# A change to a kernel

A Trainium2 kernel in raw Bass. Each change is traced through the code before it is run; then its result is given, and at the end why.

## The inputs

From the reference program:

~~~python
D_MODEL = 1024
BATCH = 1
SEQ = 256
DEPTH = 1
D_MIX = D_MODEL
D_LRU = D_MIX // 2
D_ATTN = D_MIX - D_LRU
N_LRU_BLOCKS = 8
LRU_BLOCK = D_LRU // N_LRU_BLOCKS
CONV_WIDTH = 4
LRU_C = 8.0
N_HEADS = 8
HEAD_DIM = D_ATTN // N_HEADS
MOBA_BLOCK = 256
MOBA_TOPK = 3
Q_CHUNK = 32
REL_BUCKETS = 32
REL_MAX_DIST = 128
N_GROUPS = 4
EXPERTS_PER_GROUP = 8
N_EXPERTS = N_GROUPS * EXPERTS_PER_GROUP
EXPERT_TOPK = 2
D_EXPERT = 256
MOE_ROWS = 128
LN_EPS = 1e-5
DEEPNORM_ALPHA = (2.0 * DEPTH) ** 0.25
DEEPNORM_BETA = (8.0 * DEPTH) ** -0.25
N_MOD = 6
D_IN_PROJ = 2 * D_LRU + 3 * D_ATTN
DEPTH_2 = 4
N_MIXERS = 3
N_SUB = 3
NORM_EPS = 1e-6
D_FF = 2816
MACARON_W = 0.5
N_A = (DEPTH_2 + 2) // 3
N_B = (DEPTH_2 + 1) // 3
N_C = DEPTH_2 // 3
N_A_VRES = max(N_A - 1, 0)
RW_HEAD = 64
RW_HEADS = D_MODEL // RW_HEAD
RW_DECAY_LORA = max(32, int(round(1.8 * D_MODEL ** 0.5 / 32)) * 32)
RW_AAA_LORA = max(32, int(round(1.8 * D_MODEL ** 0.5 / 32)) * 32)
RW_GN_EPS = 64e-5
MB_GROUPS = 8
def setup_inputs(seed=0):
    out = dict(first_inputs(seed))
    for name, value in second_inputs(seed + 1).items():
        if name != "x":
            out[name + "_2"] = value
    return out
def setup_inputs(seed=0):
    import zlib
    import numpy as np
    out = dict(_drawn_inputs(seed))
    spreads = {}
    factors = {'b_ada': 3.141,
     'conv_b': 7.651,
     'w_gate_a': 2.778,
     'b_gate_a': 8.0,
     'b_gate_x': 8.0,
     'norm_lru_g': 8.0,
     'norm_attn_g': 8.0,
     'b_router_group': 8.0,
     'b_router_expert': 26.595,
     'rw_w1_2': 8.0,
     'rw_w2_2': 8.0,
     'rw_a0_2': 6.151,
     'rw_k_k_2': 3.685,
     'rw_k_a_2': 3.339,
     'rw_ln_w_2': 5.434,
     'rw_ln_b_2': 8.0,
     'rw_v0_2': 64.0,
     'rw_v1_2': 21.52,
     'mb_conv_b_2': 7.457,
     'mb_D_2': 3.614,
     'mb_norm_g_2': 4.056,
     'sw_q_norm_2': 8.0,
     'sw_k_norm_2': 8.0,
     'sw_sinks_2': 64.0,
     'rw_v2_2': 8.0}
    for name, (base, spread) in spreads.items():
        noise = np.random.default_rng([zlib.crc32(name.encode()), seed]).standard_normal(out[name].shape)
        drawn = base * np.exp(spread * noise) if base else spread * noise
        out[name] = jnp.asarray(drawn.astype(out[name].dtype))
    for name, factor in factors.items():
        out[name] = (out[name] * factor).astype(out[name].dtype)
    return out
~~~

## The kernel

This version passes the check below. Parts that the changes do not touch are left out, as marked.

~~~python
from contextlib import ExitStack
import numpy as np
import concourse.bass as bass
from concourse import mybir
P = 128
SEQ = 256
D = 1024
KC = D // P
D_LRU, D_ATTN = 512, 512
HEADS_A, HEAD = 8, 64
REL_BUCKETS, REL_MAX_DIST = 32, 128
N_GROUPS, PER_GROUP = 4, 8
# ... lines 13 to 21 left out
MB_INNER, MB_GROUPS, MB_STATE, MB_HEADS = 2 * D, 8, 128, 32
# ... lines 23 to 96 left out
    place, fill, last = {}, [], {}
# ... lines 98 to 111 left out
    rows, at = [], 0
    for u in range(len(fill)):
        rows.append(None if u in repeated else at)
# ... lines 115 to 179 left out
    place, at = {}, 0
# ... lines 181 to 188 left out
        at, n = place[name]
# ... lines 190 to 214 left out
    at, n = place["router_b"]
# ... lines 216 to 222 left out
    place, at = {}, 0
# ... lines 224 to 231 left out
        at, n = place[name]
# ... lines 233 to 268 left out
        self.sem = nc.semaphore(name).__enter__()
        self.before = 0
        self.made = 0
    def count(self, n):
        self.made += n
        return n
    def at(self, k):
        return self.before + k
# ... lines 277 to 280 left out
        self.rows, _ = stream_rows(place, fill)
# ... lines 282 to 284 left out
        at = nc.sbuf_base
# ... lines 286 to 288 left out
        at = nc.sbuf_base
        self.bufs = sb("bufs", [P, 10, 2048])
# ... lines 291 to 295 left out
        at = nc.sbuf_base
# ... lines 297 to 305 left out
        self.by_token = sb("by_token", [P, 8])
# ... lines 307 to 309 left out
        self.state = sb("state", [P, 2, 512])
        self.narrow = self.state[:, 0, :].rearrange("p (b t) -> p b t", b=2)
        self.psum = nc.alloc_psum_tensor("banks", [P, 8, 512], F32)
# ... lines 313 to 324 left out
        at, n = const_plan()[0][name]
        return self.consts[:, at:at + n]
    def load_const(self, sync, name, dst):
        at, n = const_plan()[0][name]
# ... lines 329 to 332 left out
        at, n = column_plan()[0][name]
        return self.cols[:, at:at + n]
    def event(self, name):
        if name not in self.names:
            self.names[name] = Event(self.nc, name)
        return self.names[name]
# ... lines 339 to 360 left out
        unit, at, n, _ = self.place[key]
# ... lines 362 to 383 left out
    unit, at, n, _ = core.place[key]
# ... lines 385 to 392 left out
    unit, at, n, _ = core.place[key]
# ... lines 394 to 396 left out
def weight_parts(core, b, key, slots, kcs=KC):
    unit, at, n, _ = core.place[key]
# ... lines 399 to 404 left out
def project_split(core, pe, b, key, slots, x, out, done, kcs=KC):
# ... lines 406 to 410 left out
        last = three_products(pe, out, [part[:, k, :] for part in w], [part[:, k, :] for part in x], k == 0, k == kcs - 1)
    core.used(pe, key, last, done)
def project_first_pair(core, pe, keys, slots, x, bank, arrived, done, kcs=KC, per=1):
# ... lines 414 to 430 left out
def chain(core, eng, name):
    s = core.event(f"{name}_step")
    def link(instruction):
        instruction.then_inc(s.sem, s.count(1))
        eng.wait_ge(s.sem, s.made)
        return instruction
    return link
# ... lines 438 to 440 left out
        def _(sync):
            s = core.event("stored")
            sync.dma_start(out.rearrange("(c p) t -> p c t", p=P), core.x[:]).then_inc(s.sem, s.count(16))
            sync.wait_ge(s.sem, s.at(16))
# ... lines 445 to 456 left out
        self.core, self.c_row = core, core.bufs[:, 3, D:2 * D]
# ... lines 458 to 469 left out
        at = 4 * LATER_HALVES[i // 4] + i % 4
# ... lines 471 to 477 left out
        core, part = self.core, slice(at, at + KC)
# ... lines 479 to 483 left out
    rows = [core.bufs[:, 1 + q, :] for q in range(2)]
# ... lines 485 to 512 left out
        def _(act):
            act.wait_ge(c_loaded.sem, c_loaded.at(16))
            act.activation(c_row, c_row, ACT.Silu).then_inc(silu_ready.sem, silu_ready.count(1))
            act.wait_ge(consts_loaded.sem, consts_loaded.at(16))
            act.activation(core.zeros[:].rearrange("p (a t) -> p a t", t=P), core.const("zeros").unsqueeze(1).to_broadcast([P, 4, P]), ACT.Copy)
            center_on_scalar(core, act, cent, squares, centered, squared)
            root_of_tokens(core, act)
            for h in range(HEADS_A):
                act.wait_ge(distances.sem, distances.at(h + 1))
                act.activation(rows[h // 4][:, (h % 4) * 512:(h % 4 + 1) * 512], bank(h), ACT.Copy)\
                    .then_inc(copied.sem, copied.count(1))
        @block.gpsimd
        def _(pool):
            pair_sums(core, pool, squares, squared, core.event("x_paired"), per=2)
# ... lines 527 to 569 left out
def pair_sums(core, pool, squares, squared, paired, per=1, offset=0, pairs=KC // 2):
# ... lines 571 to 574 left out
def token_sums(core, pe, rows, bank, arrived, summed, n=KC, per=1, first=0):
# ... lines 576 to 596 left out
        last = pe.matmul(core.psum[:, bank, 0:SEQ], core.const("ones"), rows[:, c, :], start=(c == 0), stop=(c == KC - 1))
    last.then_inc(summed.sem, summed.count(1))
def spread_tokens(core, pe, column, bank, spread, at=0):
    for t in range(2):
        last = pe.matmul(core.psum[:, bank, at + t * P:at + (t + 1) * P],
                         core.by_token[:, column + t:column + t + 1].to_broadcast([P, P]), core.const("ident"),
                         start=True, stop=True)
# ... lines 604 to 606 left out
        at = t * heads + 2 * c
        last = pe.matmul(core.psum[:, bank, at:at + 2], rows[:, c, t * P:(t + 1) * P], core.const("heads")[:, 0:P:HEAD], start=True, stop=True)
# ... lines 609 to 616 left out
def root_of_tokens(core, act, turn=0, n=2):
# ... lines 618 to 620 left out
def inverse_root_of_tokens(core, dve, bank, count, eps, turn=0, n=2):
# ... lines 622 to 627 left out
    def __init__(self, core, kind, squares, bank, eps=NORM_EPS, turn=0):
        self.core, self.kind, self.squares, self.bank, self.eps, self.turn = core, kind, squares, bank, eps, turn
# ... lines 630 to 635 left out
        core = self.core
# ... lines 637 to 671 left out
def center_stage(core, cent, squares, gain, shift, dst, mean_bank, pre=None, then=None, next_bank=6, before=None, beside=None):
# ... lines 673 to 675 left out
        after = NextNorm(core, then, squares, next_bank, turn=1) if then else None
        center_paired = core.event("center_paired")
        @block.tensor
        def _(pe):
            inverse = core.event("inverse")
            token_sums(core, pe, squares[:, 0:KC:2, :], 4, center_paired, summed, n=KC // 2)
            pe.wait_ge(inverse.sem, inverse.at(1))
            spread_tokens(core, pe, 2, ROOT_BANK, spread)
            if after:
                after.on_tensor(pe)
        @block.scalar
        def _(act):
            center_on_scalar(core, act, cent, squares, centered, squared)
            root_of_tokens(core, act)
            for c in range(KC):
                apply_shift(core, act, dst, cent, shift, c, shifted)
                if c and then == "root":
                    after.square(act, c - 1)
            if then == "root":
                after.square(act, KC - 1)
                root_of_tokens(core, act, turn=1)
        @block.gpsimd
        def _(pool):
            if beside:
                beside(pool)
            pair_sums(core, pool, squares, squared, center_paired, per=2)
            if after:
                after.on_gpsimd(pool)
# ... lines 704 to 724 left out
        def _(pool):
            later.load(pool, LATER_SUMS["output"][0:4])
        @block.tensor
        def _(pe):
            inverse = core.event("inverse")
            token_sums(core, pe, squares, 4, squared, summed, n=n)
            token_sums(core, pe, squares, 6, squared, summed, n=n, first=n)
            pe.wait_ge(inverse.sem, inverse.at(1))
            for q in range(2):
                spread_tokens(core, pe, 2 + 2 * q, ROOT_BANK, spread, at=q * SEQ)
        @block.scalar
        def _(act):
            for c in range(KC):
                act.activation(squares[:, c, :], rows[:, c, :], ACT.Square).then_inc(squared.sem, squared.count(1))
            root_of_tokens(core, act, n=4)
        @block.vector
        def _(dve):
            for number in LATER_SUMS["pair_norm"]:
                later.sum(dve, number)
            dve.wait_ge(summed.sem, summed.at(2))
            inverse_root_of_tokens(core, dve, 4, float(n * P), LN_EPS, n=4)
            dve.wait_ge(spread.sem, spread.at(2))
            for c in range(KC):
                dve.scalar_tensor_tensor(rows[:, c, :], rows[:, c, :], gains[c // n][:, c % n:c % n + 1],
                                         core.psum[:, ROOT_BANK, (c // n) * SEQ:(c // n + 1) * SEQ], ALU.mult, ALU.mult)
    core.end_stage()
def glu_stage(core, key, n, src, residual, ada=None, shift=None, early=0, pre=None, then=None, next_key=None, ahead=None):
    nc = core.nc
    unit0 = core.place[(key, 0)][0]
    work = core.bufs[:, 8, :]
# ... lines 755 to 759 left out
    after = NextNorm(core, then, core.buf(6), 0) if then else None
# ... lines 761 to 798 left out
        def _(sync):
            if ranges:
                sync.dma_start(c_row, core.c_rows[1:2, :].to_broadcast([P, D])).then_inc(c_loaded.sem, c_loaded.count(16))
            core.load_ahead(sync, (key, n - 1))
# ... lines 803 to 957 left out
            def _(pool):
                after.on_gpsimd(pool)
# ... lines 960 to 1087 left out
    core.split_early = len(ahead[0]) if ahead else 0
# ... lines 1089 to 1114 left out
        def _(pool):
            pool.wait_ge(rows_stored.sem, rows_stored.made)
            later.load(pool, LATER_SUMS["recurrence"])
        @block.sync
        def _(sync):
            core.load_ahead(sync, None, SLOTS - 1)
            sync.wait_ge(u_low.sem, u_low.at(KC))
            core.load_ahead(sync, ("gate_x", 0))
# ... lines 1123 to 1200 left out
def lru_stage(core, xc, y_act, out, r, i, a, th, u, bias, later):
    lam, s = core.col("lam"), core.small
    neg, pos, e, t, z, sp, c8, nc8 = (s[:, 4 * k:4 * k + 4] for k in range(8))
    with core.nc.Block() as block:
        gate_sums, sigmoids, small_exp, small_in, rates, decays, roots, root_in = (
# ... lines 1206 to 1209 left out
        def _(sync):
            for t in range(2):
                for h in range(HEADS_A):
                    src = bass.AP(core.scratch.tensor, h * 2 * SEQ + (SEQ - 1) - t * P, [[HEADS_A * 2 * SEQ - 1, P], [1, SEQ]])
                    sync.dma_start(bias[:, h, t, :], src).then_inc(read.sem, read.count(16))
            sync.wait_ge(read.sem, read.at(16 * 16))
        @block.tensor
        def _(pe):
            for g, key in enumerate(("gate_a", "gate_x")):
                w = core.weights(pe, (key, 0)).rearrange("p (c m) -> p c m", c=4)
                for c in range(4):
                    last = pe.matmul(bank(g)[:, c, :], w[:, c, :], xc[:, c, :], start=True, stop=True)
                core.used(pe, (key, 0), last, gate_sums)
# ... lines 1223 to 1261 left out
def attention_stage(core, heads, q, k, v, bias, out, s_buf, p_buf, pt_buf, sinks=None, beside=None):
# ... lines 1263 to 1266 left out
    with core.nc.Block() as block:
        scored, maxed, exped, normed, turned, turned_sb, attended, stored = (
# ... lines 1269 to 1271 left out
            def _(pool):
                beside(pool)
# ... lines 1274 to 1333 left out
        def _(act):
# ... lines 1335 to 1344 left out
            def turned_copy(h):
                act.wait_ge(turned.sem, turned.at(h + 1))
                if h >= 2:
                    act.wait_ge(attended.sem, attended.at(h - 1))
                act.activation(pt_buf(h), bank(1, h), ACT.Copy).then_inc(turned_sb.sem, turned_sb.count(1))
# ... lines 1350 to 1365 left out
    after = NextNorm(core, "mean", None, 6)
# ... lines 1367 to 1372 left out
        def _(pool):
            later.load(pool, LATER_SUMS["output"][4:11])
            later.load(pool, LATER_SUMS["center"])
        @block.sync
        def _(sync):
            core.load_ahead(sync, ("w_out", KC - 1))
        @block.tensor
        def _(pe):
            project_first_pair(core, pe, keys[0:2], w_slots, (high, low), core.psum[:, 0, :], u_low, projected, per=2)
            for b in range(2, KC):
                project_split(core, pe, b, keys[b], w_slots, (high, low), y[:, b, :], projected)
            after.on_tensor(pe)
        @block.scalar
        def _(act):
            for c in range(0, KC, 2):
                act.activation(high[:, c:c + 2, :], merged[:, c:c + 2, :], ACT.Copy).then_inc(u_high.sem, u_high.count(1))
                if c in (0, 2):
                    weight_high(core, act, c // 2, keys[c // 2], w_slots, projected)
            for b in range(2, KC):
                weight_high(core, act, b, keys[b], w_slots, projected)
# ... lines 1393 to 1414 left out
def output_stage(core, key, n, rows, high, low, slots, residual, pre, next_key=None):
    y = core.psum[:, 0:4, :].rearrange("p b (c t) -> p (b c) t", t=SEQ)
    after = NextNorm(core, "root", core.buf(9), 4)
# ... lines 1418 to 1421 left out
    with core.nc.Block() as block:
# ... lines 1423 to 1426 left out
        def _(sync):
            core.load_ahead(sync, keys[-1])
        @block.tensor
        def _(pe):
            project_first_pair(core, pe, keys[0:2], slots, (high, low), core.psum[:, 0, :], u_low, projected, kcs=n, per=2)
            for b in range(2, KC):
                project_split(core, pe, b, keys[b], slots, (high, low), y[:, b, :], projected, kcs=n)
            after.on_tensor(pe)
# ... lines 1435 to 1448 left out
        def _(pool):
            after.on_gpsimd(pool)
        @block.vector
        def _(dve):
# ... lines 1453 to 1462 left out
            for b in range(next_early):
                dve.wait_ge(w_high.sem, w_high.at(KC + b + 1))
                dve.tensor_tensor(w_split[:, b, 1, :], piece(b), w_split[:, b, 0, :].bitcast(F32), ALU.subtract).then_inc(w_low.sem, 1)
# ... lines 1466 to 1471 left out
def moe_stage(core, u, residual, gate):
# ... lines 1473 to 1479 left out
    at = 2 * n
# ... lines 1481 to 1509 left out
    turned = lambda j: core.psum[:, 2 + (j + 1) % 2, 0:SEQ]
# ... lines 1511 to 1513 left out
    after = NextNorm(core, "mean", None, 0)
# ... lines 1515 to 1531 left out
    with nc.Block() as block:
# ... lines 1533 to 1543 left out
        def _(sync):
            core.load_ahead(sync, ("router", 0))
            sync.dma_start(gate_c_row, core.c_rows[0:1, :].to_broadcast([P, D])).then_inc(c_loaded.sem, c_loaded.count(16))
            sync.dma_start(c_row, core.c_rows[1:2, :].to_broadcast([P, D])).then_inc(c_loaded.sem, c_loaded.count(16))
            core.load_ahead(sync, None, unit0 + N_EXPERTS)
            sync.wait_ge(index_ready.sem, index_ready.at(1))
            core.group_base = sync.value_load(core.group_index[0:1, 0:1], min_val=0, max_val=G - 1) * E + core.rows[unit0]
            core.load_ahead(sync, ("moe", units - 1))
        @block.tensor
        def _(pe):
# ... lines 1554 to 1560 left out
            def weight(number, j, b, columns):
# ... lines 1562 to 1677 left out
        def _(act):
# ... lines 1679 to 1685 left out
            def hidden_high(j):
# ... lines 1687 to 1689 left out
                act.activation(h_split[:, j % 2, 0, :], turned(j), ACT.Copy).then_inc(h_high.sem, h_high.count(1))
# ... lines 1691 to 1736 left out
            act.activation(ge, ge, ACT.Exp).then_inc(softened.sem, softened.count(1))
# ... lines 1738 to 1740 left out
            act.activation(ed, ed, ACT.Exp).then_inc(softened.sem, softened.count(1))
# ... lines 1742 to 1774 left out
        def _(pool):
            for i in range(2 * WINDOWS - 2):
                pool.wait_ge(y_scaled.sem, y_scaled.at(i + 1))
                rows = core.x[:, 4 * (i % 2):4 * (i % 2) + 4, :].rearrange("p c t -> p (c t)")
                pool.tensor_tensor(rows, rows, scaled_y, ALU.add).then_inc(x_added.sem, x_added.count(1))
        @block.vector
        def _(dve):
# ... lines 1782 to 1827 left out
            dve.tensor_tensor(ge, lg, bc(gtop, G), ALU.subtract).then_inc(soft_in.sem, soft_in.count(1))
# ... lines 1829 to 1852 left out
            dve.tensor_tensor(ed, m2, m1, ALU.subtract).then_inc(soft_in.sem, soft_in.count(1))
# ... lines 1854 to 1897 left out
def first_block(core, x_in):
# ... lines 1899 to 1908 left out
    bias = core.buf(8, 2).rearrange("p (h a) t -> p h a t", h=HEADS_A)
    lru_stage(core, xc, y_act, lru_out, core.spare[:].rearrange("p (c t) -> p c t", t=SEQ), core.buf(6)[:, 0:4, :], core.buf(6)[:, 4:8, :],
              core.buf(4)[:, 0:4, :], core.buf(4)[:, 4:8, :], bias, later)
    rows = lambda x, h: x[HEAD * (h % 2):HEAD * (h % 2) + HEAD, h // 2, :]
# ... lines 1913 to 1936 left out
    center_stage(core, core.buf(1), core.buf(2), core.gain, sh2, u, 7, before=shift_sums)
    moe_stage(core, u, residual(g2), g2)
    center_stage(core, core.buf(0), core.buf(1), core.col("ln2_g"), core.col("ln2_b"), core.x, 0, first_gain, "root")
def window_projection_stage(core, rows, shift, qk, v_tok, squares, gains):
# ... lines 1941 to 1943 left out
    with core.nc.Block() as block:
# ... lines 1945 to 1947 left out
        heads = 24
# ... lines 1949 to 1957 left out
        def _(sync):
            core.load_ahead(sync, ("sw_v", 0))
            core.load_const(sync, "band", core.bufs[:, 7, D:D + 2 * SEQ])
        @block.tensor
        def _(pe):
# ... lines 1963 to 1983 left out
            for c in range(12):
                spread_by_token(core, pe, spread_bank(c), values, c, heads).then_inc(spread.sem, spread.count(1))
# ... lines 1986 to 2044 left out
    rows = lambda x, c, h: x[HEAD * (h % 2):HEAD * (h % 2) + HEAD, c, :]
# ... lines 2046 to 2055 left out
def rwkv_wide_stage(core, n, h, dx, xs, outs, narrow_inputs, shift):
# ... lines 2057 to 2065 left out
    with core.nc.Block() as block:
# ... lines 2067 to 2074 left out
        def _(sync):
            core.load_ahead(sync, keys[-1])
        @block.gpsimd
        def _(pool):
            for c in range(KC):
                pool.wait_ge(shifted.sem, shifted.at(c + 1))
                pool.tensor_tensor(dx[:, c, 1:], h[:, c, :SEQ - 1], h[:, c, 1:], ALU.subtract)
                pool.tensor_scalar(dx[:, c, 0:1], h[:, c, 0:1], -1.0, None, ALU.mult)\
                    .then_inc(dx_ready.sem, dx_ready.count(1))
# ... lines 2084 to 2158 left out
        def _(dve):
# ... lines 2160 to 2169 left out
            def low_pair(job, q):
                dve.wait_ge(x_high.sem, x_high.at(KC + 4 * (job - 1) + q + 1))
                dve.tensor_tensor(lows[job][:, 2 * q:2 * q + 2, :], xs(job)[:, 2 * q:2 * q + 2, :],
                                  highs[job][:, 2 * q:2 * q + 2, :].bitcast(F32), ALU.subtract).then_inc(x_low.sem, x_low.count(1))
# ... lines 2174 to 2217 left out
        at = RW_HEADS - 2 - 2 * c
        last = pe.matmul(out, slide[:, at:at + RW_HEADS], x[:, c, :], start=(c == 0), stop=(c == KC - 1))
# ... lines 2220 to 2223 left out
        last = pe.matmul(out[base:base + HEAD, c * SEQ:(c + 1) * SEQ],
                         core.const("ident")[0:RW_HEADS, h:h + 1].to_broadcast([RW_HEADS, HEAD]), by_head, start=True, stop=True)
    return last
def rwkv_scale_stage(core, n, h, dx, x_w, x_g, x_a, r, k, v, lw, a, g):
# ... lines 2228 to 2236 left out
    rate = -float(np.exp(-0.5))
# ... lines 2238 to 2241 left out
        sig = {x: core.event(x) for x in names}
# ... lines 2243 to 2250 left out
        def _(sync):
            core.load_ahead(sync, None, core.place[(f"g2{n}", 1)][0] + SLOTS - 1)
            if n == 0:
                sync.wait_ge(sig["v_first_stored"].sem, sig["v_first_stored"].made)
        @block.gpsimd
        def _(pool):
            pool.memset(narrow[32:HEAD, 1, :], 0.0)
            made(pool.memset(narrow[HEAD:P, 1, :], 0.0), "padded")
# ... lines 2259 to 2419 left out
def rwkv_chunk_stage(core, r, k, v, a, b, squares, wides, tails, rest, centering):
# ... lines 2421 to 2432 left out
    state = core.state[:, 0, :].rearrange("p (c m) -> p c m", m=HEAD)
# ... lines 2434 to 2453 left out
    with core.nc.Block() as block:
# ... lines 2455 to 2458 left out
        sig = {x: core.event(x) for x in names}
# ... lines 2460 to 2464 left out
        def _(pe):
# ... lines 2466 to 2487 left out
            def turn_k_and_b(n, g):
                if n:
                    wait(pe, "y_sb", through(n - 1, g))
                    wait(pe, "state_sb", through(n - 1, g))
# ... lines 2492 to 2504 left out
            def products_with_k(n, g, part):
                if part == 0:
                    wait(pe, "turned_sb", through(n, g))
# ... lines 2508 to 2655 left out
        def _(act):
            def copy(out, src, waited, count, signal):
# ... lines 2658 to 2684 left out
            def y_copies(n):
                for g in both:
                    here = lambda x: x[:, 4 * g:4 * g + 4, n * P:(n + 1) * P]
                    y = banks(g)[:, 0, :].rearrange("p (c t) -> p c t", c=4)
                    wait(act, "y_sums", through(n, g))
# ... lines 2690 to 2711 left out
        def _(pool):
            for n in range(2):
                for level in range(1, LEVELS):
                    for g in both:
                        if level == 1:
                            wait(pool, "ab_sb", through(n, g))
                        if n or level > 1:
                            wait(pool, "level_x", level_through(n, g, level) - 2)
                        done(pool.tensor_tensor(masked[g], ab_[g], above[:, level, :].unsqueeze(1).to_broadcast([P, 8, HALF]), ALU.mult),
                             "level_mask")
        @block.vector
        def _(dve):
# ... lines 2724 to 2746 left out
            def k_copies(n, part):
                for g in both:
                    wait(dve, "k_products", 4 * n + 2 * part + g + 1)
                    heads = slice(4 * part, 4 * part + 4)
# ... lines 2751 to 2775 left out
            def states():
                for g in both:
                    wait(dve, "state_sums", g + 1)
# ... lines 2779 to 2783 left out
                for g in both:
                    wait(dve, "state_sb", g + 1)
# ... lines 2786 to 2789 left out
            done(dve.scalar_tensor_tensor(centering, core.const("heads"), -1.0 / HEAD, ident, ALU.mult, ALU.add), "padded")
# ... lines 2791 to 2818 left out
def rwkv_norm_stage(core, n, y, cent, squares, bonus, g, out, loads):
    values = core.small[:, 256:256 + 2 * RW_HEADS]
    pair = lambda x, q: x[:, 2 * q:2 * q + 2, :]
    with core.nc.Block() as block:
# ... lines 2823 to 2827 left out
        def _(sync):
            core.load_ahead(sync, None, loads)
        @block.tensor
        def _(pe):
            for c in range(KC):
                last = sums_by_token(core, pe, squares, c, 5, RW_HEADS)
            last.then_inc(summed.sem, summed.count(1))
            pe.wait_ge(inverse.sem, inverse.at(1))
            for c in range(KC):
                spread_by_token(core, pe, root_bank(c), values, c, RW_HEADS).then_inc(spread.sem, spread.count(1))
        @block.scalar
        def _(act):
            def with_bias(q):
                for c in (2 * q, 2 * q + 1):
                    last = act.activation(bonus[:, c, :], bonus[:, c, :], ACT.Identity, bias=core.col(f"ln_b{n}")[:, c:c + 1])
                last.then_inc(bonus_ready.sem, bonus_ready.count(1))
            with_bias(0)
            act.wait_ge(scaled.sem, scaled.at(1))
            act.activation(values, values, ACT.Sqrt).then_inc(rooted.sem, rooted.count(1))
            for q in range(1, KC // 2):
                with_bias(q)
# ... lines 2849 to 2869 left out
def rwkv(core, i):
# ... lines 2871 to 2878 left out
    rwkv_chunk_stage(core, r, k, v, core.buf(0), a, core.buf(2), idle, [tail[:, q * 2048:(q + 1) * 2048] for q in range(2)],
                     [core.bufs[:, 1, 0:1024], core.bufs[:, 1, 1024:2048], core.spare[:]], core.small[:, 512:512 + P])
# ... lines 2881 to 2883 left out
def mamba_projection_stage(core, rows, shift, z, xbc, raw, dt_raw):
# ... lines 2885 to 2889 left out
    with core.nc.Block() as block:
# ... lines 2891 to 2895 left out
        def _(sync):
            core.load_ahead(sync, ("mb_in", 2 * pairs))
        @block.tensor
        def _(pe):
# ... lines 2900 to 2908 left out
            for part in range(2):
                for k in range(KC):
                    last = pe.matmul(core.psum[0:MB_HEADS, 7, 0:SEQ], w[:, k, :], u[part][:, k, :].bitcast(F32),
# ... lines 2912 to 2914 left out
        def _(act):
# ... lines 2916 to 2918 left out
            def first_taps(q):
                act.wait_ge(evacuated.sem, evacuated.at(z_pairs + q + 1))
                for c in (2 * q, 2 * q + 1):
                    e = act.activation(xbc[:, c, :], raws[q % 3][:, c % 2, 0:SEQ], ACT.Identity,
                                       bias=core.col("mb_conv_b")[:, c:c + 1], scale=core.col("mb_conv_w")[:, c:c + 1])
# ... lines 2924 to 2951 left out
        def _(dve):
            link = chain(core, dve, "dve")
# ... lines 2954 to 2980 left out
                    else:
                        taps(q, 2)
                        taps(q, 3)
# ... lines 2984 to 2998 stand in the diff
            for n, (src, dst, ck, q) in enumerate(groups):
                if n >= 7:
                    pe.wait_ge(turned_sb.sem, turned_sb.at(n - 6))
# ... lines 3002 to 3009 stand in the diff
        def _(act):
            act.wait_ge(exp_in.sem, exp_in.at(1))
            act.activation(a_neg, core.col("mb_A_log")[0:H, :], ACT.Exp)
            act.activation(e, e, ACT.Exp).then_inc(exped.sem, exped.count(1))
            act.wait_ge(acum_ready.sem, acum_ready.at(1))
            act.activation(decay[:, 0:P], acum[:, 0:P], ACT.Exp, bias=acum[:, P - 1:P], scale=-1.0)\
                .then_inc(decay_ready.sem, decay_ready.count(1))
            for n, (src, dst, ck, q) in enumerate(groups):
                act.wait_ge(turned.sem, turned.at(n + 1))
                act.activation(dst[:, ck, 4 * q * P:4 * (q + 1) * P], core.psum[:, n % 7, :], ACT.Copy)\
                    .then_inc(turned_sb.sem, turned_sb.count(1))
        @block.vector
        def _(dve):
            link = chain(core, dve, "dve")
            link(dve.tensor_scalar(dt_raw, dt_raw, core.col("mb_dt_bias")[0:H, :], None, ALU.add))
            link(dve.tensor_scalar(pos, dt_raw, 0.0, None, ALU.max))
            dve.scalar_tensor_tensor(e, dt_raw, -1.0, dt_raw, ALU.mult, ALU.min).then_inc(exp_in.sem, exp_in.count(1))
            dve.wait_ge(exped.sem, exped.at(1))
            log1p_series(dve, link, dt, e, t, s)
            link(dve.tensor_tensor(dt, dt, pos, ALU.add))
            link(dve.tensor_scalar(t, dt, a_neg, -1.0, ALU.mult, ALU.mult))
            for ck in range(2):
# ... lines 3032 to 3048 stand in the diff
    upto = core.const("causal")[:, P:2 * P]
    values = core.small[:, 256:256 + 2 * MB_GROUPS]
    with core.nc.Block() as block:
        gated, squared, summed, scaled, rooted, inverse, spread = (
# ... lines 3053 to 3059 stand in the diff
        def _(pe):
            def pairs_and_rows(g):
                if g:
                    pe.wait_ge(sig["cb_sb"].sem, sig["cb_sb"].at(g))
                for a in range(2):
                    now = slice(a * P, (a + 1) * P)
                    last = pe.matmul(core.psum[:, 0, now], b[:, g, now], c_[:, g, now], start=True, stop=True)
                last.then_inc(sig["cb_sums"].sem, sig["cb_sums"].count(1))
                if g >= 2:
                    pe.wait_ge(sig["diffs"].sem, sig["diffs"].at(g - 1))
                    pe.wait_ge(sig["rows_exp"].sem, sig["rows_exp"].at(g - 1))
                for h in range(4):
                    last = pe.matmul(rows[g % 2][:, h, :, :], core.const("ident")[0:H, 4 * g + h:4 * g + h + 1].to_broadcast([H, P]), acum,
                                     start=True, stop=True)
                last.then_inc(sig["row_sums"].sem, sig["row_sums"].count(1))
            def square_sums(g):
                pe.wait_ge(squared.sem, squared.at(g + 1))
                for t in range(2):
                    for c in (2 * g, 2 * g + 1):
                        last = pe.matmul(core.psum[:, 5, t * MB_GROUPS + g:t * MB_GROUPS + g + 1], z[:, c, t * P:(t + 1) * P],
                                         core.const("ones")[:, 0:1], start=(c == 2 * g), stop=(c == 2 * g + 1))
                return last
            def state_sums(g):
                pe.wait_ge(sig["xw_sb"].sem, sig["xw_sb"].at(g + 1))
                if g:
                    pe.wait_ge(sig["state_sb"].sem, sig["state_sb"].at(g))
                pe.matmul(core.psum[:, 3, 0:4 * HEAD], b_tok[:, 0, g * P:(g + 1) * P], xw, start=True, stop=True)\
                    .then_inc(sig["state_sums"].sem, sig["state_sums"].count(1))
            pairs_and_rows(0)
            state_sums(0)
            pairs_and_rows(1)
# ... lines 3091 to 3096 stand in the diff
                if g:
                    pe.wait_ge(sig["y_sb"].sem, sig["y_sb"].at(g))
                for h in range(4):
                    base = HEAD * (h % 2)
# ... lines 3101 to 3107 stand in the diff
                if g + 2 < MB_GROUPS:
                    pairs_and_rows(g + 2)
                if g:
                    square_sums(g - 1)
            square_sums(MB_GROUPS - 1).then_inc(summed.sem, summed.count(1))
            pe.wait_ge(inverse.sem, inverse.at(1))
            for g in range(MB_GROUPS):
                for t in range(2):
                    at = t * MB_GROUPS + g
                    last = pe.matmul(spread_bank(g)[:, t * P:(t + 1) * P], values[:, at:at + 1].to_broadcast([P, P]), core.const("ident"),
                                     start=True, stop=True)
                last.then_inc(spread.sem, spread.count(1))
        @block.scalar
        def _(act):
            def square(g):
# ... lines 3123 to 3135 stand in the diff
                    act.wait_ge(sig["y_sums"].sem, sig["y_sums"].at(g))
                act.activation(state, core.psum[:, 3, 0:4 * HEAD], ACT.Copy)\
                    .then_inc(sig["state_sb"].sem, sig["state_sb"].count(1))
            decays(0)
            row_exps(0)
            state_copy(0)
            for g in range(MB_GROUPS):
                if g + 1 < MB_GROUPS:
                    decays(g + 1)
                    row_exps(g + 1)
                    state_copy(g + 1)
# ... lines 3147 to 3174 stand in the diff
            def row_parts(g):
# ... lines 3176 to 3199 stand in the diff
                    last = dve.scalar_tensor_tensor(x[:, 2 * g + c, :], x[:, 2 * g + c, :], core.col("mb_D")[:, 2 * g + c:2 * g + c + 1],
                                                    y[:, c, :], ALU.mult, ALU.add)
                last.then_inc(sig["y_sb"].sem, sig["y_sb"].count(1))
# ... lines 3203 to 3210 stand in the diff
            dve.wait_ge(rooted.sem, rooted.at(1))
            dve.reciprocal(values, values).then_inc(inverse.sem, inverse.count(1))
            for c in range(2 * MB_GROUPS):
# ... lines 3214 to 3217 left out
def mamba(core, i):
    u, z, x = core.buf(0), core.buf(1, 2), core.buf(3, 2)
    xbc = core.buf(3, 4)
    b, c_ = core.buf(5), core.buf(6)
    x_tok = core.bufs[:, 7:9, :]
# ... lines 3223 to 3231 stand in the diff
EARLY_RANGES = 4
def adaln_gain(core, dve, link, i, sub):
    scale = core.mod[:, (3 * sub + 1) * KC:(3 * sub + 2) * KC]
    g = core.col(f"norm_g{i}")[:, sub * KC:(sub + 1) * KC]
    if sub < 2:
        made = (slice(0, EARLY_RANGES * KC), slice(EARLY_RANGES * KC, 9 * KC))[sub]
# ... lines 3238 to 3241 left out
def layer_ffn(core, i, s, early, next_key=None, ahead=None):
    sub = 2 * s
    shift, gate = (core.mod[:, (3 * sub + v) * KC:(3 * sub + v + 1) * KC] for v in (0, 2))
    last = i + 1 == DEPTH_2 and s == 1
# ... lines 3246 to 3256 left out
    layer_ffn(core, i, 0, early=2 if i else 0, ahead=([(first, 0), (first, 1)], core.weight_slots(8)[0:2]))
    (rwkv, mamba, window_attention)[i % 3](core, i)
    layer_ffn(core, i, 1, early=0 if i % 3 == 1 else 3, next_key=f"ffn{i + 1}0" if i + 1 < DEPTH_2 else None)
def build(nc, place, fill, parts, stream, ada, c_rows, cols, consts, rel_bias, x_in, out):
    core = Core(nc, stream, cols, consts, place, fill)
    core.rel_bias, core.ada = rel_bias, ada
    core.c_rows = c_rows
    core.scratch = nc.dram_tensor("bias_rows", (P, HEADS_A, 2 * SEQ), F32, kind="Internal").ap()
    core.v_first = nc.dram_tensor("v_first", (P, KC, SEQ), F32, kind="Internal").ap()
# ... lines 3266 to 3276 left out
    rows, count = stream_rows(place, fill)
    stream = np.zeros((count, P, UNIT), np.float32)
    weights = weight_arrays(inp)
    for key, (unit, at, n, _) in place.items():
# ... lines 3281 to 3298 left out
~~~

## The check

Each version is built for the chip and then run in the instruction-level simulator with its race detector on. The run must end, and the outputs must be finite and agree with the reference within bounds. A version can fail by a data race, a semaphore race, a deadlock, NaN or inf, wrong values, a read of memory that it has not written, or a refusal by the build. The simulator fills memory that was never written with NaN and refuses most reads of bytes that still belong to an earlier tile. The race detector takes semaphore waits and drains, with what follows from them, as order. Queue order serves between TensorE's matmuls and transposes, except in the row-tile case below; on another engine it does not order a compute instruction's write after an earlier compute instruction's read, whatever the distance. It also counts as data races, when nothing orders them, two engines on one PSUM bank and 32-partition quadrant, reads included; two matmuls from different row tiles of one tiling mode into one bank and quadrant; and two Pool instructions in which different Q7 cores both read or both write the same 16 partitions, the cores being counted from each operand's start partition. A wait on an engine's compute instruction covers its earlier compute instructions. Most reads of SBUF or PSUM bytes last written under another tensor's name are refused, padding included.

## Change 1, to the kernel above

~~~diff
--- before.py
+++ after.py
@@ -2984,15 +2984,15 @@
             dve.wait_ge(projected.sem, projected.at(2 * pairs + 1))
             dve.tensor_copy(dt_raw, core.psum[0:MB_HEADS, 7, 0:SEQ])
     core.end_stage()
-def mamba_prepare_stage(core, x, b, x_tok, b_tok, work, dt_raw, acum, by_token):
+def mamba_prepare_stage(core, x, b, x_tok, b_tok, work, dt_raw, acum, by_token, minus):
     H = MB_HEADS
     rows = lambda q: work[0:H, q * SEQ:(q + 1) * SEQ]
     e, t, s, dt, decay, pos = (rows(q) for q in range(6))
     a_neg = core.small[0:H, 0:1]
     ident = core.const("ident")
     with core.nc.Block() as block:
-        exp_in, exped, rate, acum_ready, decay_ready, dt_tokens, turned, turned_sb, dt_weight = (core.event(q) for q in (
-            "exp_in", "exped", "rate", "acum_ready", "decay_ready", "dt_tokens", "turned", "turned_sb", "dt_weight"))
+        exp_in, exped, rate, acum_ready, decay_ready, dt_tokens, turned, turned_sb = (core.event(q) for q in (
+            "exp_in", "exped", "rate", "acum_ready", "decay_ready", "dt_tokens", "turned", "turned_sb"))
         groups = [(x, x_tok, ck, q) for ck in range(2) for q in range(4)] + [(b, b_tok, 0, q) for q in range(2)]
         @block.tensor
         def _(pe):
@@ -3002,8 +3002,8 @@
                 for c in range(4):
                     last = pe.transpose(core.psum[:, n % 7, c * P:(c + 1) * P], src[:, 4 * q + c, ck * P:(ck + 1) * P], ident)
                 last.then_inc(turned.sem, turned.count(1))
-            pe.wait_ge(dt_weight.sem, dt_weight.at(1))
-            for n, (src, ck) in enumerate(((dt, 0), (dt, 1), (acum, 0), (acum, 1), (pos, 0))):
+            pe.wait_ge(decay_ready.sem, decay_ready.at(1))
+            for n, (src, ck) in enumerate(((dt, 0), (dt, 1), (acum, 0), (acum, 1), (decay, 0))):
                 last = pe.transpose(core.psum[:, 7, n * H:(n + 1) * H], src[:, ck * P:(ck + 1) * P], ident[0:H, 0:H])
             last.then_inc(dt_tokens.sem, dt_tokens.count(1))
         @block.scalar
@@ -3032,17 +3032,15 @@
                 last = dve.tensor_tensor_scan(acum[:, ck * P:(ck + 1) * P], core.const("ones")[0:H, :], t[:, ck * P:(ck + 1) * P],
                                               0.0, ALU.mult, ALU.add)
             last.then_inc(acum_ready.sem, acum_ready.count(1))
-            dve.wait_ge(decay_ready.sem, decay_ready.at(1))
-            dve.tensor_tensor(pos[:, 0:P], dt[:, 0:P], decay[:, 0:P], ALU.mult).then_inc(dt_weight.sem, dt_weight.count(1))
             dve.wait_ge(dt_tokens.sem, dt_tokens.at(1))
             dve.tensor_copy(by_token, core.psum[:, 7, 0:5 * H])
+            dve.tensor_scalar(minus, core.psum[:, 7, 2 * H:4 * H], -1.0, None, ALU.mult)
     core.end_stage()
-def mamba_scan_stage(core, x, z, b, c_, x_tok, b_tok, acum, by_token, part, decay, row_part, state):
+def mamba_scan_stage(core, x, z, b, c_, x_tok, b_tok, acum, by_token, minus, part, decay, row_part, state):
     H = MB_HEADS
-    dt, ac = (by_token[:, q * 2 * H:(q + 1) * 2 * H].rearrange("p (a h) -> p a h", a=2) for q in range(2))
+    dt, ac, minus_ac = (q.rearrange("p (a h) -> p a h", a=2) for q in (by_token[:, 0:2 * H], by_token[:, 2 * H:4 * H], minus))
     weight = by_token[:, 4 * H:5 * H]
-    m = part[:, 0:1024].rearrange("p (h a t) -> p h a t", h=4, a=2)
-    d = decay.rearrange("p (h a t) -> p h a t", h=4, a=2)
+    m = [q.rearrange("p (h a t) -> p h a t", h=4, a=2) for q in (part[:, 0:1024], decay)]
     cs = [q.rearrange("p (h t) -> p h t", h=4) for q in (part[:, 1024:1536], row_part)]
     cb = part[:, 1536:1792].rearrange("p (a t) -> p a t", a=2)
     xw = part[:, 1792:2048]
@@ -3053,7 +3051,7 @@
             core.event(s) for s in ("evacuated", "squared", "square_sum", "scaled", "rooted", "inverse", "spread"))
         def spread_bank(g):
             return core.psum[:, (6, 7, 1, 2)[g // 2], (g % 2) * SEQ:(g % 2 + 1) * SEQ]
-        names = ("cb_sums", "cb_sb", "row_sums", "diffs", "decays", "rows_exp", "cs_sb", "xw_sb", "state_sums", "state_sb", "m_sb", "y_sums", "y_sb")
+        names = ("cb_sums", "cb_sb", "row_sums", "diffs", "decays", "rows_exp", "cs_sb", "xw_sb", "x_dt", "state_sums", "state_sb", "m_sb", "y_sums", "y_sb")
         sig = {q: core.event(q) for q in names}
         rows = [core.psum[:, at:at + 2, :].rearrange("p b (h a t) -> p (b h) a t", h=2, a=2) for at in (1, 6)]
         @block.tensor
@@ -3091,6 +3089,7 @@
             for g in range(MB_GROUPS):
                 if g + 1 < MB_GROUPS:
                     state_sums(g + 1)
+                pe.wait_ge(sig["x_dt"].sem, sig["x_dt"].at(g + 1))
                 pe.wait_ge(sig["m_sb"].sem, sig["m_sb"].at(g + 1))
                 pe.wait_ge(sig["cs_sb"].sem, sig["cs_sb"].at(g + 1))
                 pe.wait_ge(sig["state_sb"].sem, sig["state_sb"].at(g + 1))
@@ -3101,7 +3100,7 @@
                     xh = lambda a: x_tok[:, a, (4 * g + h) * HEAD:(4 * g + h + 1) * HEAD]
                     for a in range(2):
                         out = core.psum[base:base + HEAD, 4, (h // 2) * SEQ + a * P:(h // 2) * SEQ + (a + 1) * P]
-                        last = pe.matmul(out, xh(a), m[:, h, a, :], start=True, stop=(a == 0))
+                        last = pe.matmul(out, xh(a), m[g % 2][:, h, a, :], start=True, stop=(a == 0))
                         if a:
                             last = pe.matmul(out, state[:, h * HEAD:(h + 1) * HEAD], cs[g % 2][:, h, :], start=False, stop=True)
                 last.then_inc(sig["y_sums"].sem, sig["y_sums"].count(1))
@@ -3123,13 +3122,17 @@
                 act.wait_ge(gated.sem, gated.at(g + 1))
                 act.activation(z[:, 2 * g:2 * g + 2, :], x[:, 2 * g:2 * g + 2, :], ACT.Square).then_inc(squared.sem, squared.count(1))
             def row_exps(g):
-                act.wait_ge(sig["diffs"].sem, sig["diffs"].at(g + 1))
+                act.wait_ge(sig["row_sums"].sem, sig["row_sums"].at(g + 1))
                 if g >= 2:
                     act.wait_ge(sig["y_sums"].sem, sig["y_sums"].at(g - 1))
                 act.activation(cs[g % 2], rows[g % 2][:, :, 1, :], ACT.Exp).then_inc(sig["rows_exp"].sem, sig["rows_exp"].count(1))
             def decays(g):
                 act.wait_ge(sig["diffs"].sem, sig["diffs"].at(g + 1))
-                act.activation(d, d, ACT.Exp).then_inc(sig["decays"].sem, sig["decays"].count(1))
+                for h in range(4):
+                    for a in range(2):
+                        last = act.activation(m[g % 2][:, h, a, :], m[g % 2][:, h, a, :], ACT.Exp,
+                                              bias=minus_ac[:, a, 4 * g + h:4 * g + h + 1])
+                last.then_inc(sig["decays"].sem, sig["decays"].count(1))
             def state_copy(g):
                 act.wait_ge(sig["state_sums"].sem, sig["state_sums"].at(g + 1))
                 if g:
@@ -3147,28 +3150,25 @@
                 square(g)
             act.wait_ge(scaled.sem, scaled.at(1))
             act.activation(values, values, ACT.Sqrt).then_inc(rooted.sem, rooted.count(1))
+        @block.gpsimd
+        def _(pool):
+            for g in range(MB_GROUPS):
+                heads = slice(4 * g, 4 * g + 4)
+                x_heads = x_tok[:, :, 4 * g * HEAD:(4 * g + 4) * HEAD].rearrange("p a (h m) -> p a h m", m=HEAD)
+                pool.tensor_tensor(x_heads, x_heads, dt[:, :, heads].unsqueeze(3).to_broadcast([P, 2, 4, HEAD]), ALU.mult)\
+                    .then_inc(sig["x_dt"].sem, sig["x_dt"].count(1))
+                pool.wait_ge(sig["x_dt"].sem, sig["x_dt"].at(g + 1))
+                if g:
+                    pool.wait_ge(sig["state_sums"].sem, sig["state_sums"].at(g))
+                pool.tensor_tensor(xw.rearrange("p (h m) -> p h m", m=HEAD), x_heads[:, 0, :, :],
+                                   weight[:, heads].unsqueeze(2).to_broadcast([P, 4, HEAD]), ALU.mult)\
+                    .then_inc(sig["xw_sb"].sem, sig["xw_sb"].count(1))
         @block.vector
         def _(dve):
-            link = chain(core, dve, "dve")
-            def weigh(g):
-                if g:
-                    dve.wait_ge(sig["state_sums"].sem, sig["state_sums"].at(g))
-                for h in range(4):
-                    head = 4 * g + h
-                    last = dve.tensor_scalar(xw[:, h * HEAD:(h + 1) * HEAD], x_tok[:, 0, head * HEAD:(head + 1) * HEAD],
-                                             weight[:, head:head + 1], None, ALU.mult)
-                last.then_inc(sig["xw_sb"].sem, sig["xw_sb"].count(1))
-            def diffs(g):
-                dve.wait_ge(sig["row_sums"].sem, sig["row_sums"].at(g + 1))
+            def pairs_kept(g):
+                dve.wait_ge(sig["cb_sums"].sem, sig["cb_sums"].at(g + 1))
                 if g:
                     dve.wait_ge(sig["m_sb"].sem, sig["m_sb"].at(g))
-                for h in range(4):
-                    for a in range(2):
-                        last = dve.tensor_scalar(d[:, h, a, :], rows[g % 2][:, h, a, :], ac[:, a, 4 * g + h:4 * g + h + 1], 0.0,
-                                                 ALU.subtract, ALU.min)
-                last.then_inc(sig["diffs"].sem, sig["diffs"].count(1))
-            def pairs_kept(g):
-                dve.wait_ge(sig["cb_sums"].sem, sig["cb_sums"].at(g + 1))
                 dve.tensor_tensor(cb, core.psum[:, 0, 0:SEQ].rearrange("p (a t) -> p a t", a=2),
                                                   upto.unsqueeze(1).to_broadcast([P, 2, P]), ALU.mult)\
                     .then_inc(sig["cb_sb"].sem, sig["cb_sb"].count(1))
@@ -3176,24 +3176,30 @@
                 dve.wait_ge(sig["rows_exp"].sem, sig["rows_exp"].at(g + 1))
                 dve.tensor_tensor(cs[g % 2], cs[g % 2], c_[:, g, P:SEQ].unsqueeze(1).to_broadcast([P, 4, P]), ALU.mult)\
                     .then_inc(sig["cs_sb"].sem, sig["cs_sb"].count(1))
-            weigh(0)
+            def diffs(g):
+                dve.wait_ge(sig["row_sums"].sem, sig["row_sums"].at(g + 1))
+                if g >= 2:
+                    dve.wait_ge(sig["y_sums"].sem, sig["y_sums"].at(g - 1))
+                dve.tensor_tensor(m[g % 2], rows[g % 2],
+                                  ac[:, :, 4 * g:4 * g + 4].rearrange("p a h -> p h a").unsqueeze(3).to_broadcast([P, 4, 2, P]), ALU.min)\
+                    .then_inc(sig["diffs"].sem, sig["diffs"].count(1))
+            def kept_decays(g):
+                dve.wait_ge(sig["decays"].sem, sig["decays"].at(g + 1))
+                dve.wait_ge(sig["cb_sb"].sem, sig["cb_sb"].at(g + 1))
+                dve.tensor_tensor(m[g % 2], m[g % 2], cb.unsqueeze(1).to_broadcast([P, 4, 2, P]), ALU.mult)\
+                    .then_inc(sig["m_sb"].sem, sig["m_sb"].count(1))
             diffs(0)
             pairs_kept(0)
-            weigh(1)
+            diffs(1)
             row_parts(0)
+            kept_decays(0)
             for g in range(MB_GROUPS):
-                dve.wait_ge(sig["decays"].sem, sig["decays"].at(g + 1))
-                dve.wait_ge(sig["cb_sb"].sem, sig["cb_sb"].at(g + 1))
-                for h in range(4):
-                    for a in range(2):
-                        last = dve.scalar_tensor_tensor(m[:, h, a, :], d[:, h, a, :], dt[:, a, 4 * g + h:4 * g + h + 1], cb[:, a, :],
-                                                        ALU.mult, ALU.mult)
-                last.then_inc(sig["m_sb"].sem, sig["m_sb"].count(1))
                 if g + 1 < MB_GROUPS:
-                    diffs(g + 1)
                     pairs_kept(g + 1)
+                    row_parts(g + 1)
+                    kept_decays(g + 1)
                 if g + 2 < MB_GROUPS:
-                    weigh(g + 2)
+                    diffs(g + 2)
                 dve.wait_ge(sig["y_sums"].sem, sig["y_sums"].at(g + 1))
                 y = core.psum[:, 4, :].rearrange("p (c t) -> p c t", c=2)
                 for c in range(2):
@@ -3203,8 +3209,6 @@
                 dve.wait_ge(sig["y_sb"].sem, sig["y_sb"].at(g + 1))
                 dve.tensor_tensor(x[:, 2 * g:2 * g + 2, :], x[:, 2 * g:2 * g + 2, :], z[:, 2 * g:2 * g + 2, :], ALU.mult)\
                     .then_inc(gated.sem, gated.count(1))
-                if g + 1 < MB_GROUPS:
-                    row_parts(g + 1)
             dve.wait_ge(summed.sem, summed.at(1))
             dve.tensor_scalar(values, core.psum[:, 5, 0:2 * MB_GROUPS], 1.0 / (2 * P), NORM_EPS, ALU.mult, ALU.add)\
                 .then_inc(scaled.sem, scaled.count(1))
@@ -3223,9 +3227,10 @@
     b_tok = core.bufs[:, 0:1, 0:1024]
     dt_raw, acum = core.state[0:MB_HEADS, 0, 0:SEQ], core.state[0:MB_HEADS, 0, SEQ:2 * SEQ]
     by_token, state = core.state[:, 1, 0:5 * MB_HEADS], core.state[:, 1, 5 * MB_HEADS:5 * MB_HEADS + 4 * HEAD]
+    minus = core.state[:, 1, 5 * MB_HEADS + 4 * HEAD:7 * MB_HEADS + 4 * HEAD]
     mamba_projection_stage(core, u, core.mod[:, 3 * KC:4 * KC], z, xbc, core.bufs[:, 9, :], dt_raw)
-    mamba_prepare_stage(core, x, b, x_tok, b_tok, core.bufs[:, 9, :], dt_raw, acum, by_token)
-    mamba_scan_stage(core, x, z, b, c_, x_tok, b_tok, acum, by_token, core.bufs[:, 9, :], core.bufs[:, 0, 1024:2048],
+    mamba_prepare_stage(core, x, b, x_tok, b_tok, core.bufs[:, 9, :], dt_raw, acum, by_token, minus)
+    mamba_scan_stage(core, x, z, b, c_, x_tok, b_tok, acum, by_token, minus, core.bufs[:, 9, :], core.bufs[:, 0, 1024:2048],
                      core.spare[:, 0:512], state)
     output_stage(core, "mb_out", MB_INNER // P, x, core.split_buf(0, 2), core.split_buf(3, 2),
                  [core.bufs_split[:, q, :] for q in (5, 6, 7)], gated_residual(core), last_gain(core, i))
~~~

### Trace

1. The diff by hunk.
 - `mamba_prepare_stage`: a new argument `minus`. Event `dt_weight` goes.
 - Prepare, tensor: waits on `decay_ready`. The fifth transpose into bank 7 takes `decay`, not `pos`.
 - Prepare, vector: the product into `pos` and its wait go. A second read of bank 7 writes `minus`.
 - Scan head: `minus_ac` is added. `m` becomes two buffers, `part[:, 0:1024]` and `decay`. `d` goes and event `x_dt` comes.
 - Scan, tensor: a wait on `x_dt`, and `m[g % 2]` as moving operand.
 - Scan, scalar: `row_exps` waits on `row_sums`. `decays` becomes eight activations with a bias.
 - Scan, gpsimd: new, scales `x_tok` in place and makes `xw`.
 - Scan, vector: `weigh` goes, `diffs` is one min, `kept_decays` is new, and the loop is reordered.
 - `mamba`: `minus` is placed in `core.state` and passed to both stages.

2. Do the prepare transposes read finished data? Scalar waits `acum_ready.at(1)` before it writes `decay[:, 0:P]` and increments `decay_ready`. Vector writes `dt`, `t` and `acum` before `acum_ready`. The tensor wait on `decay_ready` therefore covers `dt` and `acum` through scalar. The fifth entry is `(decay, 0)`, which reads columns 0:128 only, exactly those written. The groups use banks `n % 7`, so bank 7 is free of scalar's copies. Closed by `pe.wait_ge(decay_ready.sem, decay_ready.at(1))`.

3. Is `minus` in bounds, and clear of neighbours? `by_token` is 0:160, `state` is 160:416, and `minus` runs from 5·32+256 = 416 to 7·32+256 = 480. `core.state` is `[P, 2, 512]`, so it fits. `dt_raw` and `acum` are in plane 0. The source is bank 7 columns 64:128, the two `acum` transposes, after `dt_tokens.at(1)`. The write is fp32 SBUF from one PSUM input. Its readers are in the next stage, behind the end of the block, as for `by_token`.

4. Is the arithmetic the same? Old: exp(min(row − ac, 0))·dt·cb. New: exp(min(row, ac) + (−ac))·cb, with dt moved into `x_tok`. min(row, ac) − ac equals min(row − ac, 0), rounding included, since the negation is exact. The sum over source tokens of x·dt·m is the old y. The state takes xw = (x·dt)·decay against the old x·(dt·decay), so it differs by rounding only. The D term reads `x`, not `x_tok`, so it stays unscaled. The second-chunk product `xh(1)` is also scaled, as `x_heads` covers both planes. No double scaling occurs: each g touches columns 256g to 256g+255 once.

5. Shapes. `rows[g % 2]` is [P, 4, 2, 128] over two banks. The `ac` slice is [P, 2, 4], turned to [P, 4, 2] and broadcast to [P, 4, 2, 128]. Each operand has three free dimensions, and there is one PSUM input. `cb.unsqueeze(1)` broadcasts to the same shape. On gpsimd, `x_heads` is [P, 2, 4, 64], dt is [P, 2, 4, 64], and `xw` is [P, 4, 64] against `x_heads[:, 0, :, :]`. All are SBUF, which matters because the Trainium skill's PSUM page bars GpSimd from PSUM. The bias `minus_ac[:, a, 4g+h : 4g+h+1]` is [P, 1] in SBUF.

6. Can `row_exps` on scalar now read banks 1–2 or 6–7 while `diffs` on vector reads them? It waits on `row_sums` and, from g=2, on `y_sums`, but not on `diffs`. The skill's PSUM page makes two engines reading one bank and quadrant a collision. Scalar's order is `decays(0)`, `row_exps(0)`, later `decays(g + 1)`, `row_exps(g + 1)`. `decays(g)` begins with `act.wait_ge(sig["diffs"].sem, sig["diffs"].at(g + 1))`, so scalar passes it before issuing `row_exps(g)`. At g=0, `diffs` ≥ 1 precedes the read of banks 1–2. At g=1, ≥ 2 precedes banks 6–7. At g=7, ≥ 8. `diffs(g+1)` is on the other bank pair. `diffs(g+2)` needs `row_sums` g+3, whose matmuls waited `rows_exp.at(g+1)`. The suspicion closes on the wait in `decays`.

7. Reuse of `m`. `diffs(2)` writes `m[0]` after `y_sums.at(1)`, which covers the matmuls of g=0 reading `m[0]`. `diffs(5)` waits `y_sums` 4, covering g=3. `diffs(7)` waits 6, covering g=5. Scalar rewrites after `diffs`, and `kept_decays(g)` waits `decays.at(g + 1)`. The last activation's increment covers the seven before it. The matmuls wait `m_sb.at(g + 1)`.

8. Reuse of `cb` and `cs`. `pairs_kept(g)` waits `m_sb.at(g)`, so `kept_decays(g-1)` has finished reading `cb`. `kept_decays(g)` waits `cb_sb.at(g+1)`, the same-engine completion wait the VectorE page asks for. `cs[g % 2]` is rewritten by scalar only after `y_sums.at(g - 1)`, covering group g−2. `row_parts` then waits `rows_exp.at(g+1)`.

9. The gpsimd chain. `x_dt` for g is followed by `pool.wait_ge(... x_dt.at(g + 1))` before `xw` reads it, which also satisfies the GPSIMD page's warning on consecutive Pool instructions. `xw` of g=1 waits `state_sums` 1, so tensor has read the old one. All operands start at partition 0, so each Q7 core keeps its own 16 partitions. Tensor waits `x_dt.at(g + 1)` before reading `xh`. Nothing else in the stage's printed lines touches `x_tok`.

10. Deadlock, first trips. Tensor: pairs 0; `state_sums(0)` with `xw_sb` 1 from gpsimd; pairs 1 needs `cb_sb` 1. Vector: `diffs(0)`, `pairs_kept(0)` gives `cb_sb` 1, `diffs(1)` needs `row_sums` 2, which follows. `row_parts(0)` and `kept_decays(0)` need scalar's `decays(0)`, `row_exps(0)`. In loop g=0, vector's `pairs_kept(1)` has `cb_sums` 2. `row_parts(1)` needs `rows_exp` 2: scalar first does `state_copy(0)`, with `state_sums` 1 available. `diffs(2)` needs `row_sums` 3 and `y_sums` 1. Tensor's y(0) needs m, cs, state and x_dt at 1, all made, then pairs 2 needs `cb_sb` 2, already made by `pairs_kept(1)`, and `diffs` 1, `rows_exp` 1.

11. Middle trip, g=3. Vector: `pairs_kept(4)` needs `cb_sums` 5, issued by tensor after y(2). `row_parts(4)` needs `rows_exp` 5; scalar reaches it after `square(2)`, which needs `gated` 3, made at the end of vector's g=2. `diffs(5)` needs `row_sums` 6 after y(3), which needs `m_sb` 4 and `cs_sb` 4 (made in the previous trip) and `y_sb` 3. Pairs 5 needs `cb_sb` 5, made at the head of this trip. Scalar's `state_copy(4)` needs `state_sums` 5 and `y_sums` 4; tensor issues state_sums(4) before y(3), needing `state_sb` 4 and `xw_sb` 5, with gpsimd needing `state_sums` 4. Tensor's `square_sums(2)` needs `squared` 3, which `square(2)` gives. No cycle appears.

12. Last trips. At g=6 vector does `pairs_kept(7)`, `row_parts(7)`, `kept_decays(7)` and no diffs. At g=7 y_sums 8 is awaited, then vector's own y_sb 8. Each signal ends at 8. The final spreads into banks 6, 7, 1, 2 follow `inverse`, after all row reads.

13. Leftovers. `link` is removed from the scan's vector block. No printed line there uses it; the four lines after the final `for c` are left out, so that remains unseen. `dt_weight` has no printed user left. `EXP` inputs are ≤ 0 on all entries, so nothing overflows.

14. Weighing: no fault was met. The riskiest new access is `row_exps` reading the row banks beside `diffs`, closed by the `diffs` wait in `decays(g)` ahead of it on scalar. Next is the double-buffered `m`, closed by `y_sums.at(g - 1)`. The forecast is a pass, with small doubt from lines left out.

Verdict before the run: it passes the check (chance of passing: 88 in 100).

### Result

The version passed the check.

## Why change 1 passed

A near version produced NaN or inf:

~~~text
NonfiniteError: dt.float32@banks_set+1280:[[4096, 128], [1, 128]]_acted has 1796 nonfinite elements, 10.9619140625%
~~~

From that version to this one (the hunks that bear on the fault; 4 others are left out):

~~~diff
--- before.py
+++ after.py
@@ -3034,11 +3034,10 @@
             last.then_inc(acum_ready.sem, acum_ready.count(1))
             dve.wait_ge(dt_tokens.sem, dt_tokens.at(1))
-            dve.tensor_copy(by_token[:, 0:2 * H], core.psum[:, 7, 0:2 * H])
-            dve.tensor_scalar(by_token[:, 2 * H:4 * H], core.psum[:, 7, 2 * H:4 * H], -1.0, None, ALU.mult)
-            dve.tensor_copy(by_token[:, 4 * H:5 * H], core.psum[:, 7, 4 * H:5 * H])
+            dve.tensor_copy(by_token, core.psum[:, 7, 0:5 * H])
+            dve.tensor_scalar(minus, core.psum[:, 7, 2 * H:4 * H], -1.0, None, ALU.mult)
     core.end_stage()
-def mamba_scan_stage(core, x, z, b, c_, x_tok, b_tok, acum, by_token, part, decay, row_part, state):
+def mamba_scan_stage(core, x, z, b, c_, x_tok, b_tok, acum, by_token, minus, part, decay, row_part, state):
     H = MB_HEADS
-    dt, minus_ac = (by_token[:, q * 2 * H:(q + 1) * 2 * H].rearrange("p (a h) -> p a h", a=2) for q in range(2))
+    dt, ac, minus_ac = (q.rearrange("p (a h) -> p a h", a=2) for q in (by_token[:, 0:2 * H], by_token[:, 2 * H:4 * H], minus))
     weight = by_token[:, 4 * H:5 * H]
     m = [q.rearrange("p (h a t) -> p h a t", h=4, a=2) for q in (part[:, 0:1024], decay)]
@@ -3123,12 +3123,13 @@
                 act.activation(z[:, 2 * g:2 * g + 2, :], x[:, 2 * g:2 * g + 2, :], ACT.Square).then_inc(squared.sem, squared.count(1))
             def row_exps(g):
-                act.activation(cs[g % 2], rows[g % 2][:, :, 1, :], ACT.Exp).then_inc(sig["rows_exp"].sem, sig["rows_exp"].count(1))
-            def decays(g):
                 act.wait_ge(sig["row_sums"].sem, sig["row_sums"].at(g + 1))
                 if g >= 2:
                     act.wait_ge(sig["y_sums"].sem, sig["y_sums"].at(g - 1))
+                act.activation(cs[g % 2], rows[g % 2][:, :, 1, :], ACT.Exp).then_inc(sig["rows_exp"].sem, sig["rows_exp"].count(1))
+            def decays(g):
+                act.wait_ge(sig["diffs"].sem, sig["diffs"].at(g + 1))
                 for h in range(4):
                     for a in range(2):
-                        last = act.activation(m[g % 2][:, h, a, :], rows[g % 2][:, h, a, :], ACT.Exp,
+                        last = act.activation(m[g % 2][:, h, a, :], m[g % 2][:, h, a, :], ACT.Exp,
                                               bias=minus_ac[:, a, 4 * g + h:4 * g + h + 1])
                 last.then_inc(sig["decays"].sem, sig["decays"].count(1))
@@ -3176,17 +3177,28 @@
                 dve.tensor_tensor(cs[g % 2], cs[g % 2], c_[:, g, P:SEQ].unsqueeze(1).to_broadcast([P, 4, P]), ALU.mult)\
                     .then_inc(sig["cs_sb"].sem, sig["cs_sb"].count(1))
+            def diffs(g):
+                dve.wait_ge(sig["row_sums"].sem, sig["row_sums"].at(g + 1))
+                if g >= 2:
+                    dve.wait_ge(sig["y_sums"].sem, sig["y_sums"].at(g - 1))
+                dve.tensor_tensor(m[g % 2], rows[g % 2],
+                                  ac[:, :, 4 * g:4 * g + 4].rearrange("p a h -> p h a").unsqueeze(3).to_broadcast([P, 4, 2, P]), ALU.min)\
+                    .then_inc(sig["diffs"].sem, sig["diffs"].count(1))
             def kept_decays(g):
                 dve.wait_ge(sig["decays"].sem, sig["decays"].at(g + 1))
                 dve.wait_ge(sig["cb_sb"].sem, sig["cb_sb"].at(g + 1))
-                dve.scalar_tensor_tensor(m[g % 2], m[g % 2], 1.0, cb.unsqueeze(1).to_broadcast([P, 4, 2, P]), ALU.min, ALU.mult)\
+                dve.tensor_tensor(m[g % 2], m[g % 2], cb.unsqueeze(1).to_broadcast([P, 4, 2, P]), ALU.mult)\
                     .then_inc(sig["m_sb"].sem, sig["m_sb"].count(1))
+            diffs(0)
             pairs_kept(0)
+            diffs(1)
+            row_parts(0)
             kept_decays(0)
-            row_parts(0)
             for g in range(MB_GROUPS):
                 if g + 1 < MB_GROUPS:
                     pairs_kept(g + 1)
+                    row_parts(g + 1)
                     kept_decays(g + 1)
-                    row_parts(g + 1)
+                if g + 2 < MB_GROUPS:
+                    diffs(g + 2)
                 dve.wait_ge(sig["y_sums"].sem, sig["y_sums"].at(g + 1))
                 y = core.psum[:, 4, :].rearrange("p (c t) -> p c t", c=2)
~~~

The likeliest place to break was the exponential of the pair decays. In prepare, `t` is `dt` times `a_neg` times -1, so `acum` falls along a chunk. Where the target token is earlier than the source, row − ac is positive and can be large. `upto` discards those entries, but only after Exp. This version clamps first: `dve.tensor_tensor(m[g % 2], rows[g % 2], ..., ALU.min)`. Exp with bias `minus_ac` then gets min(row, ac) − ac, at most 0. Scalar's wait `sig["diffs"].at(g + 1)` makes it read the clamped values.

The near version fed `rows[g % 2][:, h, a, :]` straight into Exp with that bias and applied `ALU.min` with 1.0 afterwards. Its message names a bank operand at +1280 of `[[4096, 128], [1, 128]]`, the one that Exp reads. 1280 = 512 + 3·256, so bank 2, column 256: h=3, a=0 of an even group. 1796 of 128·128 = 16384 values is 10.96 %. The later min would have turned inf into 1.0, but the check refuses inf on the way. The rule comes from the stated check and the message; the overflow follows from the code.

The trace in hindsight. The forecast was right. Step 4 decided it: min(row, ac) − ac equals min(row − ac, 0), and step 13 drew the consequence for overflow. Step 13 is too wide in "`EXP` inputs are ≤ 0 on all entries": prepare also runs Exp on `mb_A_log`, whose sign is not printed; within the scan the bound holds. The closing step ranked the bank pairing and `m` reuse as riskiest, while the near version shows the clamp's position mattered. Step 11's placement of `square(2)` is borne out by the diff, whose context line `square(g)` stands in scalar's loop after `state_copy(g + 1)`. Step 13 left `link` open in omitted lines. The pass settles that: a leftover use would have stopped the build.

To carry over. When a clamp and an exponential are reordered or split between engines, check that the bound is applied to the Exp input on every entry, including entries that a later mask discards.
